# A change to a kernel

A Trainium2 kernel in Tile. Each change is traced through the code before it is run; then its result is given, and at the end why.

## The inputs

From the reference program:

~~~python
D_MODEL = 1024
BATCH = 1
SEQ = 256
DEPTH = 1
D_MIX = D_MODEL
D_LRU = D_MIX // 2
D_ATTN = D_MIX - D_LRU
N_LRU_BLOCKS = 8
LRU_BLOCK = D_LRU // N_LRU_BLOCKS
CONV_WIDTH = 4
LRU_C = 8.0
N_HEADS = 8
HEAD_DIM = D_ATTN // N_HEADS
MOBA_BLOCK = 256
MOBA_TOPK = 3
Q_CHUNK = 32
REL_BUCKETS = 32
REL_MAX_DIST = 128
N_GROUPS = 4
EXPERTS_PER_GROUP = 8
N_EXPERTS = N_GROUPS * EXPERTS_PER_GROUP
EXPERT_TOPK = 2
D_EXPERT = 256
MOE_ROWS = 128
LN_EPS = 1e-5
DEEPNORM_ALPHA = (2.0 * DEPTH) ** 0.25
DEEPNORM_BETA = (8.0 * DEPTH) ** -0.25
N_MOD = 6
D_IN_PROJ = 2 * D_LRU + 3 * D_ATTN
kernel_name = 'hymba_rglru_moba_hmoe_deepnorm_layer'
~~~

The reference program's inputs, by name, type and shape:

~~~text
x: float32 [1, 256, 1024]
c: float32 [1, 1024]
w_ada: float32 [1, 1024, 6144]
b_ada: float32 [1, 6144]
w_in: float32 [1, 1024, 2560]
conv_w: float32 [1, 4, 512]
conv_b: float32 [1, 512]
w_gate_a: float32 [1, 8, 64, 64]
b_gate_a: float32 [1, 8, 64]
w_gate_x: float32 [1, 8, 64, 64]
b_gate_x: float32 [1, 8, 64]
lru_lambda: float32 [1, 512]
rel_bias: float32 [32, 8]
norm_lru_g: float32 [1, 512]
norm_attn_g: float32 [1, 512]
w_out: float32 [1, 1024, 1024]
ln1_g: float32 [1, 1024]
ln1_b: float32 [1, 1024]
w_router_group: float32 [1, 1024, 4]
b_router_group: float32 [1, 4]
w_router_expert: float32 [1, 1024, 32]
b_router_expert: float32 [1, 32]
w1: float32 [1, 32, 1024, 256]
w3: float32 [1, 32, 1024, 256]
w2: float32 [1, 32, 256, 1024]
ln2_g: float32 [1, 1024]
ln2_b: float32 [1, 1024]
~~~

## The kernel

This version passes the check below. Parts that the changes do not touch are left out, as marked.

~~~python
import math
from contextlib import ExitStack
import numpy as np
import concourse.bass as bass
import concourse.tile as tile
from concourse import mybir
from concourse._compat import with_exitstack
F32 = mybir.dt.float32
F32R = mybir.dt.float32r
BF = mybir.dt.bfloat16
I32 = mybir.dt.int32
U32 = mybir.dt.uint32
AF = mybir.ActivationFunctionType
OP = mybir.AluOpType
AX = mybir.AxisListType
PSUM = bass.MemoryType.PSUM
DRAM = bass.MemoryType.DRAM
S, D = 256, 1024
H, DH = 8, 64
NE, DE = 32, 256
KD = D // 128
EPS = 1e-5
ALPHA = 2.0 ** 0.25
LRU_C = 8.0
NEG = -1e30
NB = 32
MAXD = 128
NS = 4
U128, U64, U32N = 7, 8, 8
UA, UB, UC = 1, 1 + U128, 1 + U128 + U64
NU = 1 + U128 + U64 + U32N
class Pack:
    def __init__(self):
        self.cols, self.at, self.n = [], {}, 0
    def put(self, name, a):
        a = np.asarray(a)
        b = np.zeros((128, a.shape[1]), np.float32)
        b[:a.shape[0]] = a
        self.at[name] = (self.n, a.shape[1])
        self.n += a.shape[1]
        self.cols.append(b)
    def array(self):
        return np.ascontiguousarray(np.concatenate(self.cols, 1))
def shape_constants(k):
    p = np.arange(128)
    e = np.arange(NE)
    k.put("flip", np.eye(128)[::-1])
    k.put("before", (p[:, None] < p[None, :]).astype(np.float32))
    k.put("e", np.tile(e, (128, 1)))
    k.put("grp", np.tile(e // 8, (128, 1)))
    k.put("stat", np.tile(np.where(e < NS, 32, 0), (128, 1)))
    k.put("seg", np.tile(np.concatenate([(e > 0)] * 3), (128, 1)))
    k.put("e32", np.tile(32 * e, (128, 1)))
    k.put("p", p[:, None])
    rel = 255 - np.arange(384)
    n = np.maximum(rel, 0)
    half = NB // 2
    big = half + np.floor(np.log(np.maximum(n, 1) / half) / math.log(MAXD / half) * half + 1e-9).astype(int)
    bucket = np.where(n < half, n, np.minimum(big, NB - 1))
    oh = np.zeros((NB + 1, 384))
    oh[bucket, np.arange(384)] = rel >= 0
    oh[NB] = rel < 0
    k.put("bucket", oh)
def pack_inputs(i):
    a = Pack()
    a.put("c", i["c"].reshape(128, KD))
    a.put("ident", np.eye(128))
    a.put("bcol", i["b_ada"].reshape(48, 128).T)
    p = np.arange(128)
    a.put("iota", np.tile(p, (128, 1)))
    a.put("slot", p[:, None] + 128 * np.arange(NU)[None, :])
    a.put("ubase", np.tile(128 * np.arange(NU), (128, 1)))
    b = Pack()
    shape_constants(b)
    b.put("rb", np.concatenate([i["rel_bias"], np.full((1, H), NEG, np.float32)], 0))
    par = [i["conv_w"][0].reshape(16, 128), i["conv_b"].reshape(4, 128), i["b_gate_a"].reshape(4, 128),
           i["b_gate_x"].reshape(4, 128), i["lru_lambda"].reshape(4, 128), i["norm_lru_g"].reshape(4, 128),
           i["norm_attn_g"].reshape(4, 128)]
    b.put("par", np.concatenate(par, 0).T)
    wr = np.concatenate([i["w_router_expert"][0], i["w_router_group"][0]], 1)
    b.put("wr", wr.reshape(KD, 128, 36).transpose(1, 0, 2).reshape(128, -1))
    b.put("br", np.concatenate([i["b_router_expert"], i["b_router_group"]], 1))
    wg = np.zeros((128, 4, 2, 128), np.float32)
    for g, name in ((0, "w_gate_a"), (1, "w_gate_x")):
        w = i[name][0].reshape(4, 2, 64, 64)
        for s in range(2):
            wg[s * 64:(s + 1) * 64, :, g, s * 64:(s + 1) * 64] = w[:, s].transpose(1, 0, 2)
    wg = np.ascontiguousarray(wg.reshape(128, -1))
    ln = np.concatenate([i["ln1_g"], i["ln1_b"], i["ln2_g"], i["ln2_b"]], 0)
    return a, b, wg, np.ascontiguousarray(ln)
PAR = {"cw": 0, "cb": 16, "ba": 20, "bx": 24, "lam": 28, "gl": 32, "ga": 36}
def arrays_of(inputs):
    i = {k: np.asarray(v) for k, v in inputs.items()}
    a, b, wg, ln = pack_inputs(i)
    r = {k: np.ascontiguousarray(i[k]) for k in ("x", "w_ada", "w_in", "w_out", "w1", "w3", "w2")}
    r["b_ada"] = np.ascontiguousarray(i["b_ada"].reshape(12, 512))
    r["pack_a"], r["pack_b"], r["w_gate"], r["ln"] = a.array(), b.array(), wg, ln
    return r, a.at, b.at
@with_exitstack
def layer(ctx: ExitStack, tc: tile.TileContext, at_a, at_b, x, w_ada, b_ada, w_in, w_out, w1, w3, w2,
          pack_a, pack_b, w_gate, ln, out, dbg=None):
    nc = tc.nc
    te, ve, se, ge, sy = nc.tensor, nc.vector, nc.scalar, nc.gpsimd, nc.sync
    dbg = dbg or {}
    def dump(name, ap):
        if name in dbg:
            sy.dma_start(dbg[name], ap)
    cst = ctx.enter_context(tc.tile_pool(name="cst", bufs=1))
    drm = ctx.enter_context(tc.tile_pool(name="drm", bufs=1, space=DRAM))
    ctx.enter_context(tc.manual_schedule())
    psc = ctx.enter_context(ExitStack())
    psa = psc.enter_context(tc.tile_pool(name="psa", bufs=1, space=PSUM, reuse_waits="tile"))
    psp = psc.enter_context(tc.tile_pool(name="psp", bufs=3, space=PSUM, reuse_waits="tile"))
    psx_ = ctx.enter_context(ExitStack())
    psx = psx_.enter_context(tc.tile_pool(name="psx", bufs=4, space=PSUM, side="right", reuse_waits="tile"))
    chain = ctx.enter_context(ExitStack())
    tmp = chain.enter_context(tc.tile_pool(name="tmp", bufs=2, side="right", reuse_waits="tile"))
    ch = chain.enter_context(tc.tile_pool(name="ch", bufs=1, side="right", reuse_waits="tile"))
    mox = ctx.enter_context(tc.tile_pool(name="mox", bufs=1))
    front = ctx.enter_context(ExitStack())
    misc = front.enter_context(tc.tile_pool(name="mis", bufs=1, reuse_waits="tile")).tile([128, 4096], F32, name="misc")
    arena = cst.tile([128, 36864], F32, name="arena")
    X = arena[:, 24576:36864]
    def slot(i):
        return arena[:, i * 4096:(i + 1) * 4096]
    def w13_at(i):
        return slot((3, 4, 5, 0)[i]) if i < 4 else X[:, (i - 4) * 4096:(i - 3) * 4096]
    def w2_at(i):
        o = 4096 + i * 2048 if i < 4 else 24576 + 8192 + (i - 4) * 2048
        return arena[:, o:o + 2048]
    def t4(i):
        return X[:, 8192 + i * 1024:8192 + (i + 1) * 1024].rearrange("p (a b) -> p a b", a=4)
    turn = [0]
    def bank(pool=None):
        turn[0] += 1
        return (pool or (psx, psp)[turn[0] % 2]).tile([128, 512], F32, name="b")
    def abank():
        return psa.tile([128, 512], F32, name="a")
    xt = ch.tile([128, 2, D], F32, name="xt")
    pka = cst.tile([128, pack_a.shape[1]], F32, name="pka")
    pkb = ch.tile([128, pack_b.shape[1]], F32, name="pkb")
    wgt = misc[:, 0:1024]
    b12 = misc[:12, 2560:3072]
    def A(name):
        o, w = at_a[name]
        return pka[:, o:o + w]
    def K(name, rows=128):
        o, w = at_b[name]
        return pkb[:rows, o:o + w]
    def P(name, m, n=1):
        o = at_b["par"][0] + PAR[name] + m
        return pkb[:, o:o + n]
    ada = w_ada[0].rearrange("(p k) n -> p k n", k=KD)
    win = w_in[0].rearrange("(k p) n -> p k n", p=128)
    wov = w_out[0].rearrange("(k p) n -> p k n", p=128)
    def load(s, src, parts=2):
        n = src.shape[1]
        t = slot(s).rearrange("p (k n) -> p k n", k=n)
        for h in range(parts):
            q = slice(h * n // parts, (h + 1) * n // parts)
            sy.dma_start(t[:, q], src[:, q])
        return t
    def load_vec(v, q, s):
        return load(s, ada[:, 4 * q:4 * q + 4, v * D:(v + 1) * D])
    def load_ada(g, q, s):
        return load(s, ada[:, 2 * q:2 * q + 2, g * 2048:(g + 1) * 2048])
    def load_win(j, s):
        return load(s, win[:, :, j * 512:(j + 1) * 512])
    def load_wo(j, s):
        return load(s, wov[:, 4 * j:4 * j + 4])
    se.dma_start(pka, pack_a)
    sy.dma_start(xt[:, 0], x[0, 0:128])
    sy.dma_start(xt[:, 1], x[0, 128:256])
    AD, W = {}, {}
    V1 = {}
    V1[1, 0] = load_vec(1, 0, 0)
    V1[1, 1] = load_vec(1, 1, 1)
    W["x"] = load_win(0, 2)
    V1[0, 0] = load_vec(0, 0, 3)
    V1[0, 1] = load_vec(0, 1, 4)
    W["y"] = load_win(1, 5)
    sy.dma_start(pkb, pack_b)
    sy.dma_start(wgt, w_gate)
    sy.dma_start(b12, b_ada)
    ident = A("ident")
    negh = cst.tile([128, 2], F32, name="negh")
    ve.memset(negh, -0.5)
    ones32 = ch.tile([128, 32], F32, name="ones32")
    ve.memset(ones32, 1.0)
    avg = ch.tile([128, 1], F32, name="avg")
    ve.memset(avg, 1.0 / (32 * 512))
    inv32 = ch.tile([128, 1], F32, name="inv32")
    ve.memset(inv32, 1.0 / 32)
    onesf = ch.tile([128, 128], F32, name="onesf")
    ge.memset(onesf, 1.0)
    oneb = ch.tile([128, 128], BF, name="oneb")
    ge.memset(oneb, 1.0)
    def rstd_of(dst, var):
        ve.tensor_scalar(dst, var, EPS, None, op0=OP.add)
        ge.tensor_tensor(dst, dst, negh[:, :dst.shape[1]], op=OP.pow)
    def stats(src):
        st = tmp.tile([128, 2, 6], F32, name="bst")
        mv = tmp.tile([128, 2], F32, name="bmv", bufs=4)
        rs = tmp.tile([128, 1], F32, name="brs", bufs=4)
        for h in range(2):
            ve.bn_stats(st[:, h], src[h] if isinstance(src, (list, tuple)) else src[:, h * 512:(h + 1) * 512])
        ve.bn_aggr(mv, st)
        rstd_of(rs, mv[:, 1:2])
        return mv, rs
    sil = ch.tile([128, KD], F32, name="sil")
    se.activation(sil, A("c"), AF.Tanh, scale=0.5)
    ve.tensor_scalar(sil, sil, 0.5, 0.5, op0=OP.mult, op1=OP.add)
    ve.tensor_mul(sil, sil, A("c"))
    cd = ch.tile([128, KD, 32], F32, name="cd")
    ve.tensor_copy(cd, sil[:, :, None].to_broadcast([128, KD, 32]))
    sel4 = ident[:, 0:128:32]
    nx = ch.tile([128, 2, D], F32, name="nx")
    nxT = [bank(psx) for _ in range(4)]
    for i in range(2):
        mv, rs = stats(xt[:, i])
        ve.tensor_scalar(nx[:, i], xt[:, i], mv[:, 0:1], rs, op0=OP.subtract, op1=OP.mult)
        for k in range(KD):
            te.transpose(nxT[k // 2][:, (k % 2) * 256 + i * 128:(k % 2) * 256 + i * 128 + 128],
                         nx[:, i, k * 128:(k + 1) * 128], ident)
    def vec_cols(v):
        pa = abank()
        for k in range(KD):
            for j in range(4):
                te.matmul(pa[32 * j:32 * j + 32, 0:256], cd[:, k], V1[v, k // 4][:, k % 4, j * 256:(j + 1) * 256],
                          start=(k == 0), stop=(k == KD - 1), skip_group_check=True, tile_position=(0, 32 * j))
        r = tmp.tile([128, 256], F32, name="row", bufs=1)
        ve.tensor_copy(r, pa[:, 0:256])
        p = bank(psp if v else psx)
        for s in range(2):
            te.matmul(p[:, s:8:2], r[:, s * 128:(s + 1) * 128], sel4, start=True, stop=True)
        return p[:, 0:8]
    mod1 = ch.tile([128, 2, 8], F32, name="mod1")
# ... lines 238 to 240 left out
    for k in range(KD):
        src = nxT[k // 2][:, (k % 2) * 256:(k % 2) * 256 + 256]
        if k % 2:
            se.activation(uT[:, k], src, AF.Copy, scale=mod1[:, 1, k:k + 1])
        else:
            ve.tensor_scalar(uT[:, k], src, mod1[:, 1, k:k + 1], None, op0=OP.mult)
    def half(bs, m):
        return bs[m // 2][:, (m % 2) * 256:(m % 2) * 256 + 256]
    def proj_T(w):
        bs = []
        for m in range(4):
            if m % 2 == 0:
                bs.append(bank(psp))
            for k in range(KD):
                te.matmul(half(bs, m), w[:, k, m * 128:(m + 1) * 128], uT[:, k], start=(k == 0), stop=(k == KD - 1))
        return bs
    px = proj_T(W["x"])
    p = vec_cols(0)
    selb = ch.tile([12, 12, 32], F32, name="selb")
# ... lines 260 to 263 left out
    shd = ch.tile([128, KD, 32], F32, name="shd")
    ve.tensor_copy(shd, mod1[:, 0, :, None].to_broadcast([128, KD, 32]))
    for k in range(KD):
        if k % 2:
            se.activation(uT[:, k], uT[:, k], AF.Identity, bias=mod1[:, 0, k:k + 1])
        else:
            ve.tensor_scalar(uT[:, k], uT[:, k], mod1[:, 0, k:k + 1], None, op0=OP.add)
    pb = bank(psx)
    for k in range(KD):
        j = k % 4
        te.matmul(pb[32 * j:32 * j + 32], shd[:, k], W["x"][:, k], start=(k < 4), stop=(k >= 4), skip_group_check=True,
                  tile_position=(0, 32 * j))
    rowx = misc[:, 2048:2560]
    se.activation(rowx, pb, AF.Copy)
    W["q"] = load_win(2, 2)
    AD[1, 2] = load_ada(1, 2, 3)
    AD[1, 3] = load_ada(1, 3, 4)
    py = [bank(psx), bank(psx)]
    def y_half(ms):
        for m in ms:
            for k in range(KD):
                te.matmul(half(py, m), W["y"][:, k, m * 128:(m + 1) * 128], uT[:, k], start=(k == 0), stop=(k == KD - 1))
    y_half([0])
    pb2 = bank(psp)
    for m in range(4):
        te.matmul(pb2[:, m:m + 1], rowx[:, m * 128:(m + 1) * 128], inv32, start=True, stop=True)
    xb = ch.tile([128, 4], F32, name="xb")
    ve.tensor_copy(xb, pb2[:, 0:4])
    pv = bank(psx)
    te.matmul(pv[:H, :384], K("rb", NB + 1), K("bucket", NB + 1), start=True, stop=True)
    vr = misc[:H, 3072:3456]
    ve.tensor_copy(vr, pv[:H, :384])
    vrd = drm.tile([H, 384], F32, name="vrd")
    ge.dma_start(vrd, vr)
    Tr = nx.rearrange("p i d -> p (i d)")
    ge.dma_start(Tr.rearrange("p (h j) -> p h j", h=H),
                 bass.AP(tensor=vrd.tensor, offset=vrd.offset, ap=[[1, 128], [384, H], [1, 256]]))
    hb = ch.tile([128, 8], F32, name="hb")
    ve.tensor_scalar(hb, P("ba", 0, 8), 0.5, None, op0=OP.mult)
    sp = ch.tile([128, 6, 4], F32, name="sp")
    lam = P("lam", 0, 4)
    a_, w_, s_, q_, acc_, r_ = [sp[:, i] for i in range(6)]
    ve.tensor_scalar(a_, lam, -1.0, None, op0=OP.mult)
    ve.tensor_tensor(a_, a_, lam, op=OP.max)
    se.activation(w_, a_, AF.Exp, scale=-1.0)
    ve.tensor_scalar(s_, w_, 2.0, None, op0=OP.add)
# ... lines 310 to 318 left out
    ve.scalar_tensor_tensor(r_, acc_, 2.0, r_, op0=OP.mult, op1=OP.add)
    cs = ch.tile([128, 2, 4], F32, name="cs")
    ve.tensor_scalar(cs[:, 0], r_, -0.5 * LRU_C, None, op0=OP.mult)
    ve.tensor_scalar(cs[:, 1], r_, 0.5 * LRU_C, None, op0=OP.mult)
    trib = ch.tile([128, 128], BF, name="trib")
    ge.tensor_copy(trib, K("before"))
    y_half([1, 2, 3])
    W["k"] = load_win(3, 5)
    xl, xc = t4(0), t4(1)
    for m in range(4):
        se.activation(xl[:, m], half(px, m), AF.Identity, bias=xb[:, m:m + 1])
        ve.tensor_scalar(xc[:, m], xl[:, m], P("cw", 12 + m), P("cb", m), op0=OP.mult, op1=OP.add)
        for j in range(1, 4):
            ve.scalar_tensor_tensor(xc[:, m, j:], xl[:, m, :S - j], P("cw", (3 - j) * 4 + m), xc[:, m, j:],
                                    op0=OP.mult, op1=OP.add)
    def ada_mm(g, q, pt):
        if q == 0:
            for j in range(4):
                te.matmul(pt[32 * j:32 * j + 32], selb[:, 4 * g + j], b12, start=True, stop=False,
                          skip_group_check=True, tile_position=(0, 32 * j))
        for k in range(2):
            for j in range(4):
                te.matmul(pt[32 * j:32 * j + 32], cd[:, 2 * q + k], AD[g, q][:, k, j * 512:(j + 1) * 512],
                          start=False, stop=(q == 3 and k == 1), skip_group_check=True, tile_position=(0, 32 * j))
    nrow = [0]
    def ada_rows(pt):
        r = misc[:, 1024 + 512 * nrow[0]:1536 + 512 * nrow[0]]
        nrow[0] += 1
        se.activation(r, pt, AF.Copy)
        return r
    def columns(rows, lo, dst, plus=None):
        p = bank(psp)
        for s in range(4):
            te.matmul(p[:, s:16:4], rows[:, s * 128:(s + 1) * 128], sel4, start=True, stop=True)
        if plus:
            ve.tensor_scalar(dst, p[:, lo:lo + 8], plus, None, op0=OP.add)
        else:
            ve.tensor_copy(dst, p[:, lo:lo + 8])
    pa1 = abank()
    ada_mm(1, 0, pa1)
    ada_mm(1, 1, pa1)
    W["v"] = load_win(4, 0)
    wo = [load_wo(0, 1)]
    pg = [[], []]
    wg = wgt.rearrange("p (m g j) -> p m g j", m=4, g=2)
    for m in range(4):
        for g in range(2):
            if m % 2 == 0:
                pg[g].append(bank((psp, psx)[g]))
            te.matmul(half(pg[g], m), wg[:, m, g], xc[:, m], start=True, stop=True)
    tha, thx = t4(2), t4(3)
    for m in range(4):
        se.activation(tha[:, m], half(pg[0], m), AF.Tanh, scale=0.5, bias=hb[:, m:m + 1])
        se.activation(thx[:, m], half(pg[1], m), AF.Tanh, scale=0.5, bias=hb[:, 4 + m:5 + m])
    av, tv = t4(0), tha
    for m in range(4):
        se.activation(av[:, m], tha[:, m], AF.Exp, scale=cs[:, 0, m:m + 1], bias=cs[:, 0, m:m + 1])
        se.activation(tv[:, m], tha[:, m], AF.Tanh, scale=cs[:, 1, m:m + 1], bias=cs[:, 1, m:m + 1])
    a2 = t4(1)
    ve.scalar_tensor_tensor(thx, thx, 1.0, xc, op0=OP.add, op1=OP.mult)
    ve.tensor_mul(a2, av, av)
    ve.scalar_tensor_tensor(a2, a2, 1.0, tv, op0=OP.add, op1=OP.mult)
    se.activation(a2, a2, AF.Sqrt, scale=0.25)
# ... lines 382 to 385 left out
    hs = t4(1)
    for m in range(4):
        ve.tensor_tensor_scan(hs[:, m], av[:, m], thx[:, m], 0.0, op0=OP.mult, op1=OP.add)
    ve.tensor_mul(hs, hs, gy)
    pq = proj_T(W["q"])
    wo.append(load_wo(1, 2))
    T = X[:, 2048:4096].rearrange("p (h t) -> p h t", h=H)
    for h in range(4):
        p = bank(psx)
        te.matmul(p, K("flip"), Tr[:, h * 512:(h + 1) * 512], start=True, stop=True)
        se.activation(T[:, 2 * h:2 * h + 2].rearrange("p a b -> p (a b)"), p, AF.Copy)
    qT = nx[:, 0].rearrange("p (m t) -> p m t", m=4)
    kT = nx[:, 1].rearrange("p (m t) -> p m t", m=4)
    for b in range(2):
        se.activation(qT[:, 2 * b:2 * b + 2].rearrange("p a b -> p (a b)"), pq[b], AF.Copy, scale=DH ** -0.5)
    ada_mm(1, 2, pa1)
    ada_mm(1, 3, pa1)
    AD[2, 0] = load_ada(2, 0, 3)
    AD[2, 1] = load_ada(2, 1, 4)
    rows1 = ada_rows(pa1)
    g1b = X[:, 7168:8192]
    for h in range(2):
        ge.partition_broadcast(g1b[:, h * 512:(h + 1) * 512], rows1[32 * h:32 * h + 1])
    for j in range(2):
        for k in range(4):
            ge.tensor_mul(wo[j][:, k], wo[j][:, k], g1b)
    for i in range(2):
        se.activation(xt[:, i], xt[:, i], AF.Copy, scale=ALPHA)
    mT = X[:, 5120:7168].rearrange("p (m t) -> p m t", m=8)
    for m in range(4):
        ve.tensor_scalar(mT[:, m], hs[:, m], P("gl", m), None, op0=OP.mult)
    sqt = t4(0)
    se.activation(sqt, hs, AF.Square)
    pk = proj_T(W["k"])
    AD[2, 2] = load_ada(2, 2, 5)
    for b in range(2):
        se.activation(kT[:, 2 * b:2 * b + 2].rearrange("p a b -> p (a b)"), pk[b], AF.Copy)
    AT = {}
    def scores(h):
        m, r = h // 2, (h % 2) * 64
        p = bank()
        te.matmul(p[:, 0:256], qT[r:r + 64, m, 128:256], kT[r:r + 64, m], start=True, stop=True)
        te.matmul(p[:, 256:384], qT[r:r + 64, m, 0:128], kT[r:r + 64, m, 0:128], start=True, stop=True)
        s = tmp.tile([128, 384], F32, name="s", bufs=3)
        z = tmp.tile([128, 6], F32, name="z", bufs=4)
        AT[h] = s, z
        ve.tensor_tensor(s[:, 0:256], p[:, 0:256], T[:, h], op=OP.add)
        ve.tensor_tensor(s[:, 256:384], p[:, 256:384], T[:, h, 128:256], op=OP.add)
        ve.tensor_reduce(z[:, 0:1], s[:, 0:256], axis=AX.X, op=OP.max, negate=True)
        ve.tensor_reduce(z[:, 1:2], s[:, 256:384], axis=AX.X, op=OP.max, negate=True)
        se.activation(s[:, 0:256], s[:, 0:256], AF.Exp, bias=z[:, 0:1], accum_out=z[:, 2:3])
        se.activation(s[:, 256:384], s[:, 256:384], AF.Exp, bias=z[:, 1:2], accum_out=z[:, 3:4])
    def norm(h):
        s, z = AT[h]
        ve.reciprocal(z[:, 4:6], z[:, 2:4])
        ve.tensor_scalar(s[:, 0:256], s[:, 0:256], z[:, 4:5], None, op0=OP.mult)
        ve.tensor_scalar(s[:, 256:384], s[:, 256:384], z[:, 5:6], None, op0=OP.mult)
    def pt(h):
        s, _ = AT[h]
        p = bank()
        te.transpose(p[:, 0:128], s[:, 256:384], ident)
        te.transpose(p[:, 128:256], s[:, 0:128], ident)
        te.transpose(p[:, 256:384], s[:, 128:256], ident)
        t = tmp.tile([128, 384], F32, name="pT", bufs=2)
        se.activation(t, p[:, :384], AF.Copy)
        AT[h] = t
    V = X[:, 4096:5120].rearrange("p (i d) -> p i d", i=2)
    sqa = t4(3)
    def v_tile(i):
        p = bank()
        for k in range(KD):
            te.matmul(p, uT[:, k, i * 128:(i + 1) * 128], W["v"][:, k], start=(k == 0), stop=(k == KD - 1))
        se.activation(V[:, i], p, AF.Copy)
    def rms_cols(sq, name, pool=None):
        p = bank(pool)
        for m in range(4):
            te.matmul(p[32 * m:32 * m + 32, :S], ones32, sq[:, m], start=True, stop=True, skip_group_check=True,
                      tile_position=(0, 32 * m))
        row = tmp.tile([128, S], F32, name="row", bufs=1)
        se.activation(row, p[:, :S], AF.Copy)
        p2 = bank(pool)
        for i in range(2):
            te.matmul(p2[:, i:i + 1], row[:, i * 128:(i + 1) * 128], avg, start=True, stop=True)
        r = ch.tile([128, 2], F32, name=name)
        rstd_of(r, p2[:, :2])
        return r
    def pv_mm(m):
        p = bank()
        for s in range(2):
            h = 2 * m + s
            te.matmul(p[s * 64:(s + 1) * 64, 0:256], V[:, 0, h * 64:(h + 1) * 64], AT[h][:, 0:256], start=True,
                      stop=False, skip_group_check=True, tile_position=(0, 64 * s))
        for s in range(2):
            h = 2 * m + s
            te.matmul(p[s * 64:(s + 1) * 64, 128:256], V[:, 1, h * 64:(h + 1) * 64], AT[h][:, 256:384], start=False,
                      stop=True, skip_group_check=True, tile_position=(0, 64 * s))
        se.activation(sqa[:, m], p[:, :S], AF.Square)
        ve.tensor_scalar(mT[:, 4 + m], p[:, :S], P("ga", m), None, op0=OP.mult)
    def wo_mm(i, h, part, pool=None):
        p = bank(pool)
        for m in range(4):
            k = 4 * part + m
            te.matmul(p, mT[:, k, i * 128:(i + 1) * 128], wo[k // 4][:, k % 4, h * 512:(h + 1) * 512],
                      start=(m == 0), stop=(m == 3))
        return p
    def base(i, h):
        p = wo_mm(i, h, 0)
        sl = slice(h * 512, (h + 1) * 512)
        ve.scalar_tensor_tensor(xt[:, i, sl], p, rl[:, i:i + 1], xt[:, i, sl], op0=OP.mult, op1=OP.add)
    scores(0)
    v_tile(0)
# ... lines 497 to 499 left out
    AD[2, 3] = load_ada(2, 3, 0)
    pa2 = abank()
    scores(2)
    norm(1)
    ada_mm(2, 0, pa2)
    pt(0)
    rl = rms_cols(sqt, "rl")
    scores(3)
    norm(2)
    base(0, 0)
    pt(1)
    scores(4)
    norm(3)
    pv_mm(0)
    base(0, 1)
# ... lines 515 to 532 left out
    ada_mm(2, 3, pa2)
    rows2 = ada_rows(pa2)
    g2b = mox.tile([128, D], F32, name="g2b")
    for h in range(2):
        ge.partition_broadcast(g2b[:, h * 512:(h + 1) * 512], rows2[64 + 32 * h:65 + 32 * h])
    pt(7)
    pv_mm(3)
# ... lines 540 to 542 left out
    for e, (a, b) in enumerate(place[:NS]):
        sy.dma_start(a[:, 0:2048], ex["w1"][e * 128:(e + 1) * 128])
        sy.dma_start(a[:, 2048:4096], ex["w3"][e * 128:(e + 1) * 128])
    lnr = t4(2).rearrange("p a b -> p (a b)")
    sy.dma_start(lnr[0:33:32], ln[0:2])
    lnb = X[:, 2048:4096].rearrange("p (i d) -> p i d", i=2)
    for i in range(2):
        ge.partition_broadcast(lnb[:, i], lnr[32 * i:32 * i + 1])
    wr = K("wr").rearrange("p (k e) -> p k e", k=KD)
    wsh = t4(1).rearrange("p a b -> p (a b)")[:, 0:KD * 72].rearrange("p (k e) -> p k e", k=KD)
    mod2 = ch.tile([128, 2, 8], F32, name="mod2")
    x2, n2 = xt, nx
    lg = ch.tile([128, 2, 40], F32, name="lg")
    ve.memset(lg, NEG)
    crow = ch.tile([128, 72], F32, name="crow")
    aid = ch.tile([128, 128], F32, name="aid")
    ve.tensor_scalar(aid, ident, ALPHA, None, op0=OP.mult)
    bss = [[wo_mm(0, h, 1, psx) for h in range(2)], None]
    ra = rms_cols(sqa, "ra", psp)
    columns(rows2, 0, mod2[:, 1], 1.0)
    columns(rows1, 8, mod2[:, 0])
    for o in (1, 0):
        ve.tensor_tensor(wsh[:, :, 36 * (1 - o):36 * (1 - o) + 36], wr, mod2[:, o, :, None].to_broadcast([128, KD, 36]),
                         op=OP.mult)
    bss[1] = [wo_mm(1, h, 1, psx) for h in range(2)]
    for e, (a, b) in enumerate(place[:NS]):
        sy.dma_start(b, ex["w2"][e * 128:(e + 1) * 128])
    def bn(i, src):
        st = tmp.tile([128, 2, 6], F32, name="bst")
        mv = tmp.tile([128, 2], F32, name="bmv", bufs=4)
        for h in range(2):
            ve.bn_stats(st[:, h], src[:, h * 512:(h + 1) * 512])
        return st, mv
    def bn_end(st, mv):
        rs = tmp.tile([128, 1], F32, name="brs", bufs=4)
        ve.bn_aggr(mv, st)
        rstd_of(rs, mv[:, 1:2])
        return mv, rs
    def z_of(i):
        for h in range(2):
            sl = slice(h * 512, (h + 1) * 512)
            ve.scalar_tensor_tensor(xt[:, i, sl], bss[i][h], ra[:, i:i + 1], xt[:, i, sl], op0=OP.mult, op1=OP.add)
        return bn_end(*bn(i, xt[:, i]))
    def x2_of(i, mv, rs):
        for h in range(2):
            sl = slice(h * 512, (h + 1) * 512)
            ve.scalar_tensor_tensor(xt[:, i, sl], xt[:, i, sl], mv[:, 0:1], lnb[:, 0, sl], op0=OP.subtract, op1=OP.mult)
            ve.scalar_tensor_tensor(xt[:, i, sl], xt[:, i, sl], rs, lnb[:, 1, sl], op0=OP.mult, op1=OP.add)
    def x2_T(i):
        x2T = t4(3 * i).rearrange("p a b -> p (a b)").rearrange("p (k t) -> p k t", k=KD)
        for b in range(2):
            p = bank(psp)
            for k in range(4):
                te.transpose(p[:, k * 128:(k + 1) * 128], x2[:, i, (4 * b + k) * 128:(4 * b + k + 1) * 128], ident)
            se.activation(x2T[:, 4 * b:4 * b + 4], p.rearrange("p (a t) -> p a t", a=4), AF.Copy)
        p = bank(psp)
        for k in range(KD):
            te.matmul(p[:, 0:36], x2T[:, k], wsh[:, k, 0:36], start=(k == 0), stop=(k == KD - 1))
        return p
    def logits(i, pl, st):
        mv, rs = st
        t = tmp.tile([128, 36], F32, name="lgt")
        ve.scalar_tensor_tensor(t, crow[:, 0:36], mv[:, 0:1], pl[:, :36], op0=OP.mult, op1=OP.add)
        ve.scalar_tensor_tensor(lg[:, i, 0:36], t, rs, crow[:, 36:72], op0=OP.mult, op1=OP.add)
    x2_of(0, *z_of(0))
    lnst = z_of(1)
    half0 = bn(0, x2[:, 0])
    x2_of(1, *lnst)
    st0 = bn_end(*half0)
    st1 = bn_end(*bn(1, x2[:, 1]))
    pl0 = x2_T(0)
    p = abank()
    for k in range(KD):
        te.matmul(p[:, 0:72], onesf, wsh[:, k], start=(k == 0), stop=False, skip_group_check=True)
    te.matmul(p[:, 36:72], onesf[0:1], K("br", 1), start=False, stop=True, skip_group_check=True)
    se.activation(crow[:, 0:36], p[:, 0:36], AF.Copy, scale=-1.0)
    se.activation(crow[:, 36:72], p[:, 36:72], AF.Copy)
    mod2p = mox.tile([128, 2, 8], F32, name="mod2p")
    p = bank(psp)
    for o, rows, lo in ((1, rows2, 0), (0, rows1, 2)):
        for h in range(2):
            for k in range(KD):
                te.matmul(p[64 * h:64 * h + 64, 8 * o + k:8 * o + k + 1], rows[:, k::KD], sel4[:, lo + h:lo + h + 1],
                          start=True, stop=True, skip_group_check=True, tile_position=(0, 64 * h))
    se.activation(mod2p[:, 0], p[:, 0:8], AF.Copy)
    se.activation(mod2p[:, 1], p[:, 8:16], AF.Copy, bias=1.0)
    pl1 = x2_T(1)
    psx_.close()
    accp = ctx.enter_context(tc.tile_pool(name="accp", bufs=1, space=PSUM, side="right", reuse_waits="tile"))
    acc = [[accp.tile([128, 512], F32, name=f"acc{i}{h}") for h in range(2)] for i in range(2)]
    logits(0, pl0, st0)
    for i in range(2):
        for h in range(2):
            te.matmul(acc[i][h], aid, x2[:, i, h * 512:(h + 1) * 512], start=True, stop=False, skip_group_check=True)
    sm = ch.tile([128, 2, 8], F32, name="sm")
    em = ch.tile([128, 2, 8], F32, name="em")
    gi = ch.tile([128, 2, 8], U32, name="gi")
    ei = ch.tile([128, 2, 8], U32, name="ei")
    mk = ch.tile([128, 2, NE], F32, name="mk")
    om = ch.tile([128, 2, 2, NE], F32, name="om")
    mb = ch.tile([128, 2, NE], BF, name="mb")
    def top(i):
        ve.max(sm[:, i], lg[:, i, NE:40])
        ve.max_index(gi[:, i], sm[:, i], lg[:, i, NE:40])
        ve.tensor_scalar(mk[:, i], K("grp"), gi[:, i, 0:1], NEG, op0=OP.not_equal, op1=OP.mult)
        ve.tensor_add(mk[:, i], mk[:, i], lg[:, i, :NE])
        ve.max(em[:, i], mk[:, i])
        ve.max_index(ei[:, i], em[:, i], mk[:, i])
        for k in range(2):
            ve.tensor_scalar(om[:, k, i], K("e"), ei[:, i, k:k + 1], None, op0=OP.is_equal)
        ve.tensor_add(mb[:, i], om[:, 0, i], om[:, 1, i])
# ... lines 654 to 656 left out
    dump("lg", lg)
    p = bank(psp)
    te.matmul(p[:, 64:96], oneb, mb[:, 0], start=True, stop=False)
    te.matmul(p[:, 64:96], oneb, mb[:, 1], start=False, stop=True)
    te.matmul(p[:, 0:32], trib, mb[:, 0], start=True, stop=True)
    te.matmul(p[:, 32:64], oneb, mb[:, 0], start=True, stop=False)
    te.matmul(p[:, 32:64], trib, mb[:, 1], start=False, stop=True)
    front.close()
    nhl = ctx.enter_context(tc.tile_pool(name="nhp", bufs=1, reuse_waits="tile")).tile([128, 2, 2, D], F32R, name="nhl")
    nmr = ch.tile([128, 2], F32, name="nmr")
    for i, (mv, rs) in enumerate((st0, st1)):
        ge.tensor_scalar(nmr[:, i:i + 1], mv[:, 0:1], rs, -1.0, op0=OP.mult, op1=OP.mult)
        se.activation(n2[:, i], x2[:, i], AF.Identity, scale=rs, bias=nmr[:, i:i + 1])
        se.activation(nhl[:, 0, i], n2[:, i], AF.Copy)
        ge.tensor_sub(nhl[:, 1, i], n2[:, i], nhl[:, 0, i])
    ns = ch.tile([128, NE], F32, name="ns")
    r = ch.tile([128, NE], F32, name="r")
    blk = ch.tile([128, 3, NE], F32, name="blk")
    inc = ch.tile([128, 3, NE], F32, name="inc")
    ve.tensor_sub(ns, p[:, 64:96], K("stat"))
    ve.tensor_scalar(r, ns, 192.0, None, op0=OP.is_gt)
# ... lines 678 to 683 left out
    eidc = ch.tile([128, 4], F32, name="eidc")
    jnk = ch.tile([128, NE], F32, name="jnk")
    for a in range(3):
        ve.scalar_tensor_tensor(jnk, inc[:, a], K("p"), onesf[:, :NE], op0=OP.is_le, op1=OP.mult,
                                accum_out=eidc[:, a:a + 1])
    nui = mox.tile([128, 3], I32, name="nui")
    ve.tensor_copy(nui, inc[:, :, NE - 1])
    p2 = bank(psp)
    for a in range(3):
        te.transpose(p2[:, a * 128:(a + 1) * 128], eidc[:, a:a + 1].to_broadcast([128, 128]), ident)
    rk = ch.tile([128, 2, NE], F32, name="rk")
    ve.tensor_copy(rk, p[:, 0:64].rearrange("p (i e) -> p i e", i=2))
    exc = ch.tile([128, 3, NE], F32, name="exc")
    pl = ch.tile([128, 6, NE], F32, name="pl")
    base_a, base_b, thr, q1, dab, dst = [pl[:, i] for i in range(6)]
    ve.tensor_sub(exc, inc, blk)
    ve.scalar_tensor_tensor(thr, blk[:, 0], 128.0, K("stat"), op0=OP.mult, op1=OP.add)
    eoi = mox.tile([128, 3, 40], I32, name="eoi")
    ve.tensor_scalar(eoi, p2[:, :384].rearrange("p (a b) -> p a b", a=3)[:, :, :40], 128.0, K("p"), op0=OP.mult,
                     op1=OP.add)
    def fetch(a, ks, at):
        def get(dst_, src, k):
            ge.indirect_dma_start(out=dst_, out_offset=None, in_=ex[src],
                                  in_offset=bass.IndirectOffsetOnAxis(ap=eoi[:, a, k:k + 1], axis=0),
                                  bounds_check=NE * 128 - 1, oob_is_err=False)
        for k, i in zip(ks, at):
            get(place[i][0][:, 0:2048], "w1", k)
            get(place[i][0][:, 2048:4096], "w3", k)
        for k, i in zip(ks, at):
            get(place[i][1], "w2", k)
# ... lines 714 to 720 left out
    ve.tensor_mul(base_b, base_b, blk[:, 2])
    ve.tensor_sub(dst, K("e32"), base_a)
    ve.tensor_add(base_b, base_b, q1)
    ve.tensor_sub(base_b, base_b, thr)
    ve.tensor_sub(dab, base_a, base_b)
    s2 = ch.tile([128, 2, NE], F32, name="s2")
    cmp_ = ch.tile([128, 2, 2, NE], F32, name="cmp")
    def bc(a):
        return a[:, None, :].to_broadcast([128, 2, NE])
# ... lines 730 to 736 left out
    sl4 = ch.tile([128, 2, 2], F32, name="sl4")
    for k in range(2):
        ve.tensor_mul(om[:, k], om[:, k], s2)
    ve.tensor_reduce(sl4, om, axis=AX.X, op=OP.add)
    sla = mox.tile([128, NU, 4], F32, name="sla")
    ve.tensor_sub(sla, sl4.rearrange("p a b -> p (a b)")[:, None, :].to_broadcast([128, NU, 4]),
                  A("ubase")[:, :, None].to_broadcast([128, NU, 4]))
    gw = ch.tile([128, 2, 2], F32, name="gw")
    gt = ch.tile([128, 2, 8], F32, name="gt")
    gs = ch.tile([128, 4, 2], F32, name="gs")
# ... lines 747 to 768 left out
    mo = ctx.enter_context(tc.tile_pool(name="mo", bufs=1, side="right", reuse_waits="tile"))
    srow = mo.tile([128, 512], F32, name="srow")
    wrow = mo.tile([128, 512], F32, name="wrow")
# ... lines 772 to 774 left out
    pm = ctx.enter_context(tc.tile_pool(name="pm", bufs=4, space=PSUM, reuse_waits="tile"))
    xg = [mo.tile([128, KD, 256], F32, name=f"xg{i}") for i in range(2)]
    def mbank():
        return pm.tile([128, 512], F32, name="m")
    def gather(us, x):
        oh = mo.tile([128, 2, 256], F32R, name="oh")
# ... lines 781 to 799 left out
    def unit(u, ng, at, x, c):
# ... lines 801 to 803 left out
        G = mo.tile([128, 256], F32R, name="G", bufs=2)
        junk = mo.tile([128, 512], F32, name="junk")
        ws = mo.tile([128, 1], F32, name="ws", bufs=2)
        ve.scalar_tensor_tensor(junk, srow, col, wrow, op0=OP.is_equal, op1=OP.mult, accum_out=ws)
# ... lines 808 to 815 left out
        hh = mo.tile([128, 256], F32, name="hh")
# ... lines 817 to 821 left out
        hT = mo.tile([128, 2, 128], F32, name="hT")
        se.activation(hT.rearrange("p a b -> p (a b)"), p[:, :256], AF.Copy)
        yh = mo.tile([128, D], F32R, name="yh")
        yl = mo.tile([128, D], F32R, name="yl")
        for h in range(2):
# ... lines 827 to 833 left out
            ys = mo.tile([128, 512], F32, name="ys", bufs=2)
# ... lines 835 to 849 left out
    def chain_of(n, j, end, one):
        if j < end:
            with tc.If(n > j):
                one(j, lambda: chain_of(n, j + 1, end, one))
    def one128(j, rest):
        if j > 1:
            fetch(0, [j], [4 + j % 2])
        if j % 2:
            gather([UA + j, UA + j + 1] if j + 1 < U128 else [UA + j], 0)
        unit(UA + j, 1, [4 + j % 2], 0, 0 if j % 2 else 1)
        rest()
# ... lines 861 to 863 left out
    def region(n, j, end, one):
        if j < end:
            with tc.If(n > one.step * j):
                one(j)
                region(n, j + 1, end, one)
    def first64(j):
        unit(UB + j, 2, [2 * j, 2 * j + 1], 1, j)
# ... lines 871 to 874 left out
    def more64(j):
        if j > 2:
            fetch(1, [2 * j, 2 * j + 1], [4, 5])
        if j > 3 and j % 2 == 0:
            gather([UB + j, UB + j + 1], 0)
        unit(UB + j, 2, [4, 5], 0, j % 2)
# ... lines 881 to 883 left out
    def one32(j):
        at = [(4 * j + g) % 6 for g in range(4)]
        ks = [4 * j + g for g in range(4)]
        if j == 1:
            fetch(2, ks[2:], at[2:])
        elif j > 1:
            fetch(2, ks, at)
        if j > 1 and j % 2 == 0:
            gather([UC + j, UC + j + 1], (j // 2 + 1) % 2)
        unit(UC + j, 4, at, (j // 2 + 1) % 2, j % 2)
# ... lines 894 to 896 left out
    sy.dma_start(lnb2, bass.AP(tensor=ln.tensor, offset=ln.offset + 2 * D, ap=[[0, 128], [D, 2], [1, D]]))
# ... lines 898 to 906 left out
def kernel(**inputs):
    import concourse.bacc as bacc
    from concourse.bass_utils import run_bass_kernel_spmd
    nc = bacc.Bacc("TRN2", target_bir_lowering=False, num_devices=1)
    arrays, at_a, at_b = arrays_of(inputs)
    args = {n: nc.dram_tensor(f"in_{n}", a.shape, mybir.dt.from_np(a.dtype), kind="ExternalInput").ap()
            for n, a in arrays.items()}
    o = nc.dram_tensor("out", (1, S, D), F32, kind="ExternalOutput").ap()
    with tile.TileContext(nc) as tc:
        layer(tc, at_a, at_b, out=o, **args)
    r = run_bass_kernel_spmd(nc, [{f"in_{n}": a for n, a in arrays.items()}], core_ids=[0])
    return r.results[0]["out"]
~~~

## The check

Each version is built for the chip and then run in the instruction-level simulator with its race detector on. The run must end, and the outputs must be finite and agree with the reference within bounds. A version can fail by a data race, a semaphore race, a deadlock, NaN or inf, wrong values, a read of memory that it has not written, or a refusal by the build. The simulator fills memory that was never written with NaN and refuses most reads of bytes that still belong to an earlier tile. Tile gives a tile its slot at its first write; tiles of one tag take their slots in the order in which the code first writes them, while other ready work may be reordered; a deadlock over slots is found when the kernel is built.

## Change 1, to the kernel above

~~~diff
--- before.py
+++ after.py
@@ -41,6 +41,16 @@
         self.cols.append(b)
     def array(self):
         return np.ascontiguousarray(np.concatenate(self.cols, 1))
+def buckets():
+    rel = 255 - np.arange(384)
+    n = np.maximum(rel, 0)
+    half = NB // 2
+    big = half + np.floor(np.log(np.maximum(n, 1) / half) / math.log(MAXD / half) * half + 1e-9).astype(int)
+    bucket = np.where(n < half, n, np.minimum(big, NB - 1))
+    oh = np.zeros((NB + 1, 384))
+    oh[bucket, np.arange(384)] = rel >= 0
+    oh[NB] = rel < 0
+    return oh
 def shape_constants(k):
     p = np.arange(128)
     e = np.arange(NE)
@@ -52,15 +62,6 @@
     k.put("seg", np.tile(np.concatenate([(e > 0)] * 3), (128, 1)))
     k.put("e32", np.tile(32 * e, (128, 1)))
     k.put("p", p[:, None])
-    rel = 255 - np.arange(384)
-    n = np.maximum(rel, 0)
-    half = NB // 2
-    big = half + np.floor(np.log(np.maximum(n, 1) / half) / math.log(MAXD / half) * half + 1e-9).astype(int)
-    bucket = np.where(n < half, n, np.minimum(big, NB - 1))
-    oh = np.zeros((NB + 1, 384))
-    oh[bucket, np.arange(384)] = rel >= 0
-    oh[NB] = rel < 0
-    k.put("bucket", oh)
 def pack_inputs(i):
     a = Pack()
     a.put("c", i["c"].reshape(128, KD))
@@ -72,7 +73,6 @@
     a.put("ubase", np.tile(128 * np.arange(NU), (128, 1)))
     b = Pack()
     shape_constants(b)
-    b.put("rb", np.concatenate([i["rel_bias"], np.full((1, H), NEG, np.float32)], 0))
     par = [i["conv_w"][0].reshape(16, 128), i["conv_b"].reshape(4, 128), i["b_gate_a"].reshape(4, 128),
            i["b_gate_x"].reshape(4, 128), i["lru_lambda"].reshape(4, 128), i["norm_lru_g"].reshape(4, 128),
            i["norm_attn_g"].reshape(4, 128)]
@@ -87,18 +87,20 @@
             wg[s * 64:(s + 1) * 64, :, g, s * 64:(s + 1) * 64] = w[:, s].transpose(1, 0, 2)
     wg = np.ascontiguousarray(wg.reshape(128, -1))
     ln = np.concatenate([i["ln1_g"], i["ln1_b"], i["ln2_g"], i["ln2_b"]], 0)
-    return a, b, wg, np.ascontiguousarray(ln)
+    rb = np.concatenate([i["rel_bias"], np.full((1, H), NEG, np.float32)], 0)
+    rb = np.ascontiguousarray(np.concatenate([buckets(), rb], 1).astype(np.float32))
+    return a, b, wg, rb, np.ascontiguousarray(ln)
 PAR = {"cw": 0, "cb": 16, "ba": 20, "bx": 24, "lam": 28, "gl": 32, "ga": 36}
 def arrays_of(inputs):
     i = {k: np.asarray(v) for k, v in inputs.items()}
-    a, b, wg, ln = pack_inputs(i)
+    a, b, wg, rb, ln = pack_inputs(i)
     r = {k: np.ascontiguousarray(i[k]) for k in ("x", "w_ada", "w_in", "w_out", "w1", "w3", "w2")}
     r["b_ada"] = np.ascontiguousarray(i["b_ada"].reshape(12, 512))
-    r["pack_a"], r["pack_b"], r["w_gate"], r["ln"] = a.array(), b.array(), wg, ln
+    r["pack_a"], r["pack_b"], r["w_gate"], r["rb"], r["ln"] = a.array(), b.array(), wg, rb, ln
     return r, a.at, b.at
 @with_exitstack
 def layer(ctx: ExitStack, tc: tile.TileContext, at_a, at_b, x, w_ada, b_ada, w_in, w_out, w1, w3, w2,
-          pack_a, pack_b, w_gate, ln, out, dbg=None):
+          pack_a, pack_b, w_gate, rb, ln, out, dbg=None):
     nc = tc.nc
     te, ve, se, ge, sy = nc.tensor, nc.vector, nc.scalar, nc.gpsimd, nc.sync
     dbg = dbg or {}
@@ -169,7 +171,9 @@
     def load_wo(j, s):
         return load(s, wov[:, 4 * j:4 * j + 4])
     se.dma_start(pka, pack_a)
+    rbt = misc[:NB + 1, 3072:3464]
     sy.dma_start(xt[:, 0], x[0, 0:128])
+    se.dma_start(rbt, rb)
     sy.dma_start(xt[:, 1], x[0, 128:256])
     AD, W = {}, {}
     V1 = {}
@@ -178,10 +182,6 @@
     W["x"] = load_win(0, 2)
     V1[0, 0] = load_vec(0, 0, 3)
     V1[0, 1] = load_vec(0, 1, 4)
-    W["y"] = load_win(1, 5)
-    sy.dma_start(pkb, pack_b)
-    sy.dma_start(wgt, w_gate)
-    sy.dma_start(b12, b_ada)
     ident = A("ident")
     negh = cst.tile([128, 2], F32, name="negh")
     ve.memset(negh, -0.5)
@@ -214,6 +214,19 @@
     cd = ch.tile([128, KD, 32], F32, name="cd")
     ve.tensor_copy(cd, sil[:, :, None].to_broadcast([128, KD, 32]))
     sel4 = ident[:, 0:128:32]
+    pv = bank(psx)
+    te.matmul(pv[:H, :384], rbt[:, 384:392], rbt[:, 0:384], start=True, stop=True)
+    vr = misc[:H, 2048:2432]
+    ve.tensor_copy(vr, pv[:H, :384])
+    vrd = drm.tile([H, 384], F32, name="vrd")
+    se.dma_start(vrd, vr)
+    Tr = X[:, 4096:6144]
+    W["y"] = load_win(1, 5)
+    sy.dma_start(Tr.rearrange("p (h j) -> p h j", h=H),
+                 bass.AP(tensor=vrd.tensor, offset=vrd.offset, ap=[[1, 128], [384, H], [1, 256]]))
+    sy.dma_start(pkb, pack_b)
+    sy.dma_start(wgt, w_gate)
+    sy.dma_start(b12, b_ada)
     nx = ch.tile([128, 2, D], F32, name="nx")
     nxT = [bank(psx) for _ in range(4)]
     for i in range(2):
@@ -289,15 +302,6 @@
         te.matmul(pb2[:, m:m + 1], rowx[:, m * 128:(m + 1) * 128], inv32, start=True, stop=True)
     xb = ch.tile([128, 4], F32, name="xb")
     ve.tensor_copy(xb, pb2[:, 0:4])
-    pv = bank(psx)
-    te.matmul(pv[:H, :384], K("rb", NB + 1), K("bucket", NB + 1), start=True, stop=True)
-    vr = misc[:H, 3072:3456]
-    ve.tensor_copy(vr, pv[:H, :384])
-    vrd = drm.tile([H, 384], F32, name="vrd")
-    ge.dma_start(vrd, vr)
-    Tr = nx.rearrange("p i d -> p (i d)")
-    ge.dma_start(Tr.rearrange("p (h j) -> p h j", h=H),
-                 bass.AP(tensor=vrd.tensor, offset=vrd.offset, ap=[[1, 128], [384, H], [1, 256]]))
     hb = ch.tile([128, 8], F32, name="hb")
     ve.tensor_scalar(hb, P("ba", 0, 8), 0.5, None, op0=OP.mult)
     sp = ch.tile([128, 6, 4], F32, name="sp")
@@ -323,6 +327,11 @@
     trib = ch.tile([128, 128], BF, name="trib")
     ge.tensor_copy(trib, K("before"))
     y_half([1, 2, 3])
+    T = X[:, 2048:4096].rearrange("p (h t) -> p h t", h=H)
+    for h in range(4):
+        p = bank(psx)
+        te.matmul(p, K("flip"), Tr[:, h * 512:(h + 1) * 512], start=True, stop=True)
+        se.activation(T[:, 2 * h:2 * h + 2].rearrange("p a b -> p (a b)"), p, AF.Copy)
     W["k"] = load_win(3, 5)
     xl, xc = t4(0), t4(1)
     for m in range(4):
@@ -346,14 +355,6 @@
         nrow[0] += 1
         se.activation(r, pt, AF.Copy)
         return r
-    def columns(rows, lo, dst, plus=None):
-        p = bank(psp)
-        for s in range(4):
-            te.matmul(p[:, s:16:4], rows[:, s * 128:(s + 1) * 128], sel4, start=True, stop=True)
-        if plus:
-            ve.tensor_scalar(dst, p[:, lo:lo + 8], plus, None, op0=OP.add)
-        else:
-            ve.tensor_copy(dst, p[:, lo:lo + 8])
     pa1 = abank()
     ada_mm(1, 0, pa1)
     ada_mm(1, 1, pa1)
@@ -389,11 +390,6 @@
     ve.tensor_mul(hs, hs, gy)
     pq = proj_T(W["q"])
     wo.append(load_wo(1, 2))
-    T = X[:, 2048:4096].rearrange("p (h t) -> p h t", h=H)
-    for h in range(4):
-        p = bank(psx)
-        te.matmul(p, K("flip"), Tr[:, h * 512:(h + 1) * 512], start=True, stop=True)
-        se.activation(T[:, 2 * h:2 * h + 2].rearrange("p a b -> p (a b)"), p, AF.Copy)
     qT = nx[:, 0].rearrange("p (m t) -> p m t", m=4)
     kT = nx[:, 1].rearrange("p (m t) -> p m t", m=4)
     for b in range(2):
@@ -456,13 +452,15 @@
         for k in range(KD):
             te.matmul(p, uT[:, k, i * 128:(i + 1) * 128], W["v"][:, k], start=(k == 0), stop=(k == KD - 1))
         se.activation(V[:, i], p, AF.Copy)
-    def rms_cols(sq, name, pool=None):
+    def rms_rows(sq, pool=None):
         p = bank(pool)
         for m in range(4):
             te.matmul(p[32 * m:32 * m + 32, :S], ones32, sq[:, m], start=True, stop=True, skip_group_check=True,
                       tile_position=(0, 32 * m))
         row = tmp.tile([128, S], F32, name="row", bufs=1)
         se.activation(row, p[:, :S], AF.Copy)
+        return row
+    def rms_cols(row, name, pool=None):
         p2 = bank(pool)
         for i in range(2):
             te.matmul(p2[:, i:i + 1], row[:, i * 128:(i + 1) * 128], avg, start=True, stop=True)
@@ -481,9 +479,11 @@
                       stop=True, skip_group_check=True, tile_position=(0, 64 * s))
         se.activation(sqa[:, m], p[:, :S], AF.Square)
         ve.tensor_scalar(mT[:, 4 + m], p[:, :S], P("ga", m), None, op0=OP.mult)
-    def wo_mm(i, h, part, pool=None):
+    def wo_mm(i, h, part, pool=None, fill=None):
         p = bank(pool)
         for m in range(4):
+            if fill:
+                fill(m)
             k = 4 * part + m
             te.matmul(p, mT[:, k, i * 128:(i + 1) * 128], wo[k // 4][:, k % 4, h * 512:(h + 1) * 512],
                       start=(m == 0), stop=(m == 3))
@@ -503,8 +503,9 @@
     norm(1)
     ada_mm(2, 0, pa2)
     pt(0)
-    rl = rms_cols(sqt, "rl")
+    row = rms_rows(sqt)
     scores(3)
+    rl = rms_cols(row, "rl")
     norm(2)
     base(0, 0)
     pt(1)
@@ -557,14 +558,21 @@
     crow = ch.tile([128, 72], F32, name="crow")
     aid = ch.tile([128, 128], F32, name="aid")
     ve.tensor_scalar(aid, ident, ALPHA, None, op0=OP.mult)
-    bss = [[wo_mm(0, h, 1, psx) for h in range(2)], None]
-    ra = rms_cols(sqa, "ra", psp)
-    columns(rows2, 0, mod2[:, 1], 1.0)
-    columns(rows1, 8, mod2[:, 0])
+    bss = [[wo_mm(0, 0, 1, psx)], []]
+    row = rms_rows(sqa, psp)
+    bss[0].append(wo_mm(0, 1, 1, psx))
+    ra = rms_cols(row, "ra", psp)
+    pc = [bank(psp), bank(psp)]
+    def column(n):
+        rows = (rows2, rows1)[n // 4]
+        te.matmul(pc[n // 4][:, n % 4:16:4], rows[:, n % 4 * 128:(n % 4 + 1) * 128], sel4, start=True, stop=True)
+    bss[1].append(wo_mm(1, 0, 1, psx, column))
+    bss[1].append(wo_mm(1, 1, 1, psx, lambda m: column(4 + m)))
+    ve.tensor_scalar(mod2[:, 1], pc[0][:, 0:8], 1.0, None, op0=OP.add)
+    ve.tensor_copy(mod2[:, 0], pc[1][:, 8:16])
     for o in (1, 0):
         ve.tensor_tensor(wsh[:, :, 36 * (1 - o):36 * (1 - o) + 36], wr, mod2[:, o, :, None].to_broadcast([128, KD, 36]),
                          op=OP.mult)
-    bss[1] = [wo_mm(1, h, 1, psx) for h in range(2)]
     for e, (a, b) in enumerate(place[:NS]):
         sy.dma_start(b, ex["w2"][e * 128:(e + 1) * 128])
     def bn(i, src):
@@ -617,23 +625,11 @@
     te.matmul(p[:, 36:72], onesf[0:1], K("br", 1), start=False, stop=True, skip_group_check=True)
     se.activation(crow[:, 0:36], p[:, 0:36], AF.Copy, scale=-1.0)
     se.activation(crow[:, 36:72], p[:, 36:72], AF.Copy)
-    mod2p = mox.tile([128, 2, 8], F32, name="mod2p")
-    p = bank(psp)
-    for o, rows, lo in ((1, rows2, 0), (0, rows1, 2)):
-        for h in range(2):
-            for k in range(KD):
-                te.matmul(p[64 * h:64 * h + 64, 8 * o + k:8 * o + k + 1], rows[:, k::KD], sel4[:, lo + h:lo + h + 1],
-                          start=True, stop=True, skip_group_check=True, tile_position=(0, 64 * h))
-    se.activation(mod2p[:, 0], p[:, 0:8], AF.Copy)
-    se.activation(mod2p[:, 1], p[:, 8:16], AF.Copy, bias=1.0)
     pl1 = x2_T(1)
     psx_.close()
     accp = ctx.enter_context(tc.tile_pool(name="accp", bufs=1, space=PSUM, side="right", reuse_waits="tile"))
     acc = [[accp.tile([128, 512], F32, name=f"acc{i}{h}") for h in range(2)] for i in range(2)]
     logits(0, pl0, st0)
-    for i in range(2):
-        for h in range(2):
-            te.matmul(acc[i][h], aid, x2[:, i, h * 512:(h + 1) * 512], start=True, stop=False, skip_group_check=True)
     sm = ch.tile([128, 2, 8], F32, name="sm")
     em = ch.tile([128, 2, 8], F32, name="em")
     gi = ch.tile([128, 2, 8], U32, name="gi")
@@ -691,6 +687,18 @@
     p2 = bank(psp)
     for a in range(3):
         te.transpose(p2[:, a * 128:(a + 1) * 128], eidc[:, a:a + 1].to_broadcast([128, 128]), ident)
+    mod2p = mox.tile([128, 2, 8], F32, name="mod2p")
+    p = bank(psp)
+    for o, rows, lo in ((1, rows2, 0), (0, rows1, 2)):
+        for h in range(2):
+            for k in range(KD):
+                te.matmul(p[64 * h:64 * h + 64, 8 * o + k:8 * o + k + 1], rows[:, k::KD], sel4[:, lo + h:lo + h + 1],
+                          start=True, stop=True, skip_group_check=True, tile_position=(0, 64 * h))
+    se.activation(mod2p[:, 0], p[:, 0:8], AF.Copy)
+    se.activation(mod2p[:, 1], p[:, 8:16], AF.Copy, bias=1.0)
+    for i in range(2):
+        for h in range(2):
+            te.matmul(acc[i][h], aid, x2[:, i, h * 512:(h + 1) * 512], start=True, stop=False, skip_group_check=True)
     rk = ch.tile([128, 2, NE], F32, name="rk")
     ve.tensor_copy(rk, p[:, 0:64].rearrange("p (i e) -> p i e", i=2))
     exc = ch.tile([128, 3, NE], F32, name="exc")
~~~

### Trace

1. The diff, in order.
- `buckets()` replaces the table in `shape_constants`; "bucket" and "rb" leave `pack_b` for a new array `rb`, [33, 392].
- `rbt = misc[:NB + 1, 3072:3464]` is loaded on the ScalarE queue. `W["y"]`, `pkb`, `wgt` and `b12` are loaded later.
- The `pv`, `vr`, `vrd`, `Tr` chain moves forward; `vr` becomes `misc[:H, 2048:2432]` and `Tr` becomes `X[:, 4096:6144]`.
- The flip matmuls into `T` move ahead of `load_win(3, 5)`.
- `columns` is removed; `rms_cols` splits into `rms_rows` and `rms_cols`.
- `wo_mm` gains `fill`; `pc` takes two psp banks.
- The `mod2p` block and the four `acc` seed matmuls move to just after the `p2` transposes.

2. The bias table. Are shapes and indices kept? `buckets()` gives 33 x 384 and `rb` 33 x 8, so the join is 392 wide; 3464 - 3072 = 392. The stationary operand `rbt[:, 384:392]` is [33, 8] and the moving operand `rbt[:, 0:384]` is [33, 384], giving [8, 384] for `pv[:H, :384]`. No `K("rb")` or `K("bucket")` remains. The argument `rb` follows the key `r["rb"]` through `**args`. Shapes close.

3. `misc` columns. `wgt` holds 0:1024, `rows1` 1024:1536, `rows2` 1536:2048, `b12` 2560:3072, `rbt` 3072:3464. The new `vr` at 2048:2432 shares columns with `rowx` at 2048:2560. `rowx` is written later in the code, after `se.dma_start(vrd, vr)`; a write after a read on one tile is a dependency that Tile tracks. No other overlap is created.

4. `Tr`. X starts at arena column 24576, so `Tr` is 28672:30720. Slots 0 to 5 end at 24576, so no weight load touches it. `T` is X 2048:4096, `V` is X 4096:5120 and `mT` is X 5120:7168. `V` and `mT` overwrite `Tr`, but both are written after the flip matmuls in the code, and the arena's accesses are tracked. `T` itself is read only from `scores`. `K("flip")` needs `pkb`, whose load precedes it. The DRAM round trip through `vrd` is write then read on one tile, also tracked, which matters because the Trainium skill's DMA page says that queue order alone does not order two DMAs.

5. psx slots at the start. With four banks, `pv` is the first and `nxT[0..3]` the next four, so `nxT[3]` takes `pv`'s bank. Can that stall for ever? The release needs `ve.tensor_copy(vr, pv[:H, :384])`, whose data need only the `rbt` load and one matmul. `nxT[3]` is first written at k = 6, i = 0, after that copy on VectorE. It closes.

6. `turn` parity. Moving `pv` and the four T banks ahead leaves the same number of `bank` calls before `scores(0)`. In the middle the order is rms_rows, scores(3), rms_cols instead of rms, rms, scores(3): still three calls. The one-buffer tag "row" is written by `rms_rows`, read by `rms_cols`, and no other "row" tile is created between them in the printed lines. It closes; lines 497 to 499 and 515 to 532 are left out.

7. `pc` and `column`. First trip: n = 0 writes `pc[0][:, 0:16:4]` from `rows2[:, 0:128]`; n = 3 writes `3:16:4`; n = 4 writes `pc[1][:, 0:16:4]` from `rows1`; n = 7 ends it. Every column 0:16 of each is written, so `pc[0][:, 0:8]` and `pc[1][:, 8:16]` match the old `lo` of 0 and 8. psp holds three banks for `rms_rows`, `rms_cols`, `pc[0]`, `pc[1]`; `pc[1]` reuses the first, already copied by ScalarE. The `wo_mm` groups lie in other banks (psx), so their open accumulations keep their written-bits. It closes.

8. The acc seeds. They use `start=True` in the accp banks and read `x2`, which is `xt`; `n2` is `nx`, so the write of `n2[:, i]` does not spoil it. They still precede `unit`, whose accumulating lines are partly left out. No fault shows.

9. The moved `mod2p` block: who owns `rows1` and `rows2` there? Both are views of `misc`. `front.close()` now comes before the block, and `nhl` is a new tile of 2 x 2 x 1024 x 4 = 16 KiB per partition, the size of `misc` at 4096 x 4. `se.activation(nhl[:, 0, i], n2[:, i], AF.Copy)` also comes before it in the code. Does a line keep `misc` alive for `rows[:, k::KD]`? None is printed. If `nhl` takes those bytes first, the matmuls read another tile's data; if its first write is made to wait for those late readers, the read could still be right. Which of these the builder does cannot be settled here, so this is a serious fault but not one certain in form.

10. The moved block also says `p = bank(psp)`. What does the name `p` mean below it? Before the block, `p` is the count bank: `te.matmul(p[:, 0:32], trib, mb[:, 0], ...)`, columns 32:64 and 64:96. `ve.tensor_sub(ns, p[:, 64:96], K("stat"))` is above the block and reads the right tile. Below it stands the unchanged line `ve.tensor_copy(rk, p[:, 0:64].rearrange("p (i e) -> p i e", i=2))`. In the passing code the transposes went to `p2`, so `p` was still the count bank. Now `p` is the `mod2p` bank.

11. What does that bank hold in columns 0:64? The writes are at `8 * o + k`: o = 1, k = 0 gives column 8; o = 1, k = 7 gives 15; o = 0, k = 0 gives 0; o = 0, k = 7 gives 7. Both h values cover partitions 0:64 and 64:128. So only columns 0:16 are written; 16:64 never are by this tile.

12. Which bytes lie under 16:64? In the printed order, psp's last tiles are the two transposes and `pl1` of `x2_T(1)`, the count bank, `p2`, then this one. With three buffers it follows `pl1`, which wrote `p[:, 0:36]`, or at any rate some earlier tile (lines 654 to 656 are left out). A `start=True` matmul clears the written-bits of the bank but leaves the data, as the Trainium skill's PSUM page says, so nothing fills 16:64. The read takes bytes of an earlier tile, on every schedule.

13. Could the run stop differently before? Step 9 may give a slot deadlock if ScalarE, waiting to write `nhl`, blocked something that the late matmuls need. Those need `eidc` from VectorE, `sel4` and a psp bank freed by the reader of `pl1`; no printed ScalarE line after the `nhl` write feeds them. So no cycle appears. A builder's own refusal of a view of a closed pool is unknown.

14. Weighing. The front moves, `pc` and the seeds close. Two faults remain, both around the moved `mod2p` block: `rows1`/`rows2` read after `misc` was given up, possible in several forms, and `rk` read from the wrong bank, certain by the rebinding of `p`. Both point to a read of bytes that hold another tile's data, ahead of any comparison of values. The forecast is a refused read at the `rk` copy, or at the `rows` matmuls before it.

Verdict before the run: it reads memory that it has not written, or goes out of bounds (chance of passing: 2 in 100).

### Result

The version read memory that it had not written, or went out of bounds.

~~~text
RuntimeError: Attempt to read data for psum tensor b_1150 (id: 79) accessed memory that's potentially conflicting with
  - b_1047 (line 138, id: 70)
  - b_1059 (line 138, id: 72)
~~~

## Trying a fix

Steps 10 to 12 found this. b_1150 (79) is the moved block's bank, read at 0:64 by the `rk` copy; b_1059 (72) fits `pl1`, and b_1047 (70) the first transposes of `x2_T(1)`. A separate name returns `p` to the counts at the `rk` copy.

~~~diff
--- before.py
+++ after.py
@@ -689,12 +689,12 @@
         te.transpose(p2[:, a * 128:(a + 1) * 128], eidc[:, a:a + 1].to_broadcast([128, 128]), ident)
     mod2p = mox.tile([128, 2, 8], F32, name="mod2p")
-    p = bank(psp)
+    p3 = bank(psp)
     for o, rows, lo in ((1, rows2, 0), (0, rows1, 2)):
         for h in range(2):
             for k in range(KD):
-                te.matmul(p[64 * h:64 * h + 64, 8 * o + k:8 * o + k + 1], rows[:, k::KD], sel4[:, lo + h:lo + h + 1],
+                te.matmul(p3[64 * h:64 * h + 64, 8 * o + k:8 * o + k + 1], rows[:, k::KD], sel4[:, lo + h:lo + h + 1],
                           start=True, stop=True, skip_group_check=True, tile_position=(0, 64 * h))
-    se.activation(mod2p[:, 0], p[:, 0:8], AF.Copy)
-    se.activation(mod2p[:, 1], p[:, 8:16], AF.Copy, bias=1.0)
+    se.activation(mod2p[:, 0], p3[:, 0:8], AF.Copy)
+    se.activation(mod2p[:, 1], p3[:, 8:16], AF.Copy, bias=1.0)
     for i in range(2):
         for h in range(2):
~~~

The `rk` copy reads the count bank again, whose columns 0:64 are all written. That bank, `p2` and `p3` now live together and fill psp's three buffers, so `p3` needs only the release of `pl1`. The risk left is `rows1` and `rows2` after `front.close()`; the failing run passed those matmuls before the `rk` read, which suggests that the first write of `nhl` waits for them. Chance of passing: 84 in 100.

The patched version passed the check.

The run confirms that the name was the fault: with `p3` the check passes, though the patched version was not run on a chip. The patch cures it, adds no order and gives up no part of the change. The pass also shows no harm from reading `rows1` and `rows2` after `front.close()`, though what orders those reads against `nhl` is not printed. That `pl1` is released in time rests on left-out lines.

## Why change 1 failed

The deciding rule is the code's name binding: a line reads the tile that its name was last bound to. In the passing kernel the `mod2p` block stood before the count bank was made, and the count bank's own `p = bank(psp)` bound the name again ahead of the `rk` copy.

A chip would be harmed: `rk` would hold modulation values and stale data in place of the counts. By the Trainium skill's PSUM page, `start=True` clears bits and not data.

The trace in hindsight. Steps 10 to 12 decided it, and the message confirms them. Step 12 left the earlier owner open because of left-out lines; the message names two owners.

Step 4 is false in "so no weight load touches it": `w13_at(5)` is `X[:, 4096:8192]`, which covers `Tr` at X 4096:6144. Its use lies in the expert loads, much later, through the left-out `place`.

Step 9's "this is a serious fault" is not borne out. The patched version keeps the `mod2p` block after `front.close()` and `nhl`'s write, and it passes; what orders the two is not printed. Step 14's "Two faults remain" falls with it: one fault. Step 13's doubt about a slot deadlock or a refusal by the builder is settled by the same pass.

To carry over. When a block is moved down a long function, list every short name it rebinds, such as `p`, and check which later lines still read the earlier binding.
